# A change to a kernel

A Trainium2 kernel in raw Bass. Each change is traced through the code before it is run; then its result is given, and at the end why.

## The inputs

From the reference program:

~~~python
D_MODEL = 1024
BATCH = 1
SEQ = 512
DEPTH = 2
GRID_W = 64
CTX_LEN = 256
N_EVEN = (DEPTH + 1) // 2
N_ODD = DEPTH // 2
EPS = 1e-6
ML_HEADS = 4
ML_DK = 64
ML_DV = 128
ML_CHUNK = 64
SC_WIDTH = D_MODEL // 2
CONV_K = 3
HYB_SIZES = (ML_HEADS * ML_DK, ML_HEADS * ML_DK, ML_HEADS * ML_DV, ML_HEADS * ML_DV, 4 * ML_HEADS, SC_WIDTH, SC_WIDTH, SC_WIDTH)
HYB_IN = sum(HYB_SIZES)
HYB_OUT = ML_HEADS * ML_DV + SC_WIDTH
ATT_HEADS = 16
KV_HEADS = 4
HEAD_DIM = 64
ATT_IN = (ATT_HEADS + 2 * KV_HEADS) * HEAD_DIM
Q_BLOCK = 128
ROPE_THETA = 10000.0
MLP_HIDDEN = 4 * D_MODEL
MEM_LEN = 256
ROPE_THETA_2 = 500000.0
MLA_HEADS = 8
MLA_NOPE = 64
MLA_ROPE = 32
MLA_V = 64
MLA_Q_LORA = 384
MLA_KV_LORA = 256
DIFF_HEADS = 8
DIFF_D = 64
DIFF_ROT = DIFF_D // 4
MEM_HEADS = 4
MEM_HD = 128
N_BRANCH = 3
D_FF = 4 * D_MODEL
DEEPNORM_ALPHA = (2 * DEPTH) ** 0.25
DEEPNORM_BETA = (8 * DEPTH) ** -0.25
LN_EPS = 1e-5
MLA_OUT = MLA_HEADS * MLA_V
DIFF_QK = DIFF_HEADS * 2 * DIFF_D
def setup_inputs(seed=0):
    out = dict(first_inputs(seed))
    for name, value in second_inputs(seed + 1).items():
        if name != "x":
            out[name + "_2"] = value
    return out
def setup_inputs(seed=0):
    import zlib
    import numpy as np
    out = dict(_drawn_inputs(seed))
    spreads = {}
    factors = {'mlstm_norm_g': 5.931,
     'q_norm_g': 8.0,
     'k_norm_g': 8.0,
     'b_gate_2': 8.0,
     'mla_q_norm_2': 8.0,
     'mla_kv_norm_2': 8.0,
     'mla_w_uq_2': 3.527,
     'diff_lambda_2': 5.394,
     'diff_subln_2': 8.0}
    for name, (base, spread) in spreads.items():
        noise = np.random.default_rng([zlib.crc32(name.encode()), seed]).standard_normal(out[name].shape)
        drawn = base * np.exp(spread * noise) if base else spread * noise
        out[name] = __import__('jax').numpy.asarray(drawn.astype(out[name].dtype))
    for name, factor in factors.items():
        out[name] = (out[name] * factor).astype(out[name].dtype)
    return out
~~~

## The kernel

This version passes the check below. Parts that the changes do not touch are left out, as marked.

~~~python
from contextlib import ExitStack, contextmanager
import concourse.bass as bass
from concourse import mybir
F32, F32R, I32 = mybir.dt.float32, mybir.dt.float32r, mybir.dt.int32
ACT, ALU, AXX, AXXY = mybir.ActivationFunctionType, mybir.AluOpType, mybir.AxisListType.X, mybir.AxisListType.XY
P = 128
D, KT = 1024, 8
CTX, SEQ = 256, 512
TOK = CTX + SEQ
HALF = TOK // 2
X0 = CTX
EPS, LN_EPS = 1e-6, 1e-5
# ... lines 13 to 26 left out
    def next(self, n=1):
        self.k += n
        return self.base + self.k
# ... lines 30 to 34 left out
        self.scored, self.exps_done, self.maxima_ready, self.combined = Count(), Count(), Count(), Count()
        self.high_done, self.low_ready, self.raw_done, self.turned_ready = Count(), Count(), Count(), Count()
        self.operands_ready, self.values_ready = Count(), Count()
# ... lines 38 to 47 left out
    def __init__(self, done, entered, free=None):
        self.done, self.entered, self.free = done, entered, free
        self.at, self.count, self.uses = 0, Count(), [Count() for _ in range(4)]
# ... lines 51 to 67 left out
def repeat(eng, trips, tiles, n_tiles, counts=(), chain=None):
# ... lines 69 to 77 left out
    tiles.at = 0
    eng.sem_inc(tiles.entered, 1)
    with eng.Fori(0, trips) as i:
# ... lines 81 to 83 left out
        if chain:
            eng.wait_ge(chain[0], chain[1].base + chain[1].k)
            assert chain[1].k < chain[2], chain[1].k
            eng.sem_inc(chain[0], chain[2] - chain[1].k)
# ... lines 88 to 90 left out
    tiles.at = 0
    for (c, s), (b, k) in zip(pairs, starts):
        c.base, c.k = b, k + trips * s
def build(nc, a, out, n_blocks, extra):
    with ExitStack() as ctx:
# ... lines 96 to 99 left out
        psum = ctx.enter_context(nc.psum_tensor("psum", [P, 8, 512], F32))
        X = sb("X", [P, KT, TOK])
        Hh, Hl = sb("Hh", [P, KT, TOK], F32R), sb("Hl", [P, KT, TOK], F32R)
        Gh, Gl = sb("Gh", [P, KT, TOK], F32R), sb("Gl", [P, KT, TOK], F32R)
        raw = sb("raw", [P, 2, WORDS])
        Wh, Wl = sb("Wh", [P, 2, WORDS], F32R), sb("Wl", [P, 2, WORDS], F32R)
        M = sb("M", [P, 4096])
        hand = sb("hand", [P, 2, 512])
        Ph, Pl = sb("Ph", [P, 2, 512], F32R), sb("Pl", [P, 2, 512], F32R)
        Qh, Ql = sb("Qh", [P, 512], F32R), sb("Ql", [P, 512], F32R)
        Kh, Kl = sb("Kh", [P, TOK], F32R), sb("Kl", [P, TOK], F32R)
        Vh, Vl = sb("Vh", [P, 6, P], F32R), sb("Vl", [P, 6, P], F32R)
        diag = sb("diag", [P, 4, P])
        S0, S1 = sb("S0", [P, 512]), sb("S1", [P, 512])
# ... lines 114 to 134 left out
        bank_free = [sem(f"bank_free{b}") for b in range(4)]
# ... lines 136 to 138 left out
        for_pe, for_act = sem("for_pe"), sem("for_act")
# ... lines 140 to 146 left out
        scored, exps_done, maxima_ready, combined = sem("scored"), sem("exps_done"), sem("maxima_ready"), sem("combined")
        high_done, low_ready, raw_done, turned_ready = sem("high_done"), sem("low_ready"), sem("raw_done"), sem("turned_ready")
        operands_ready, values_ready = sem("operands_ready"), sem("values_ready")
# ... lines 150 to 193 left out
        def _(pool):
            pool.sem_inc(w_low, 2)
            with pool.Fori(0, n_blocks // 2) as i:
                for s in range(2):
                    pool.wait_ge(w_high, 2 * i + s + 1)
                    for q in range(4):
                        c = slice(q * WORDS // 4, (q + 1) * WORDS // 4)
                        last = pool.tensor_tensor(Wl[:, s, c], raw[:, s, c], Wh[:, s, c].bitcast(F32), ALU.subtract)
# ... lines 202 to 209 left out
    at = 0
# ... lines 211 to 217 left out
        lo, hi = max(t0, p0), min(t0 + n, p0 + pn)
# ... lines 219 to 227 left out
def latent_scratch(v):
    M = v["M"]
# ... lines 230 to 236 left out
def norm_scratch(v, at):
    M = v["M"]
# ... lines 239 to 251 left out
def act_program(nc, block, v, n_blocks, extra):
    X, M, hand, raw, Wh, psum, vec, lvec, sc, tab = (v[n] for n in ("X", "M", "hand", "raw", "Wh", "psum", "vec", "lvec", "sc", "tab"))
    S0, S1, D32 = v["S0"], v["S1"], v["D32"]
    handed, hand_free, a_chain, for_act = v["handed"], v["hand_free"], v["a_chain"], v["for_act"]
    @block.scalar
    def _(act):
# ... lines 258 to 309 left out
        def shifted_layer_norm(bcol, residual):
# ... lines 311 to 314 left out
            for k in range(KT):
                act.wait_ge(for_act, wants.next())
                bias = v["lvec"][:, bcol + k:bcol + k + 1]
                act.activation(v["Hh"][:, k, X0:TOK], scaled[k % 4], ACT.Identity, bias=bias).then_inc(handed, 1)
# ... lines 319 to 323 left out
        def shifted_rms(segs, layer, which, at=1024):
# ... lines 325 to 358 left out
        act.sem_inc(hand_free, 2)
# ... lines 360 to 377 left out
        for h in range(ML_HEADS):
            point = used_beside_ada(2, point)
            point = used_beside_ada(2, point)
            for group, n in ((0, CTX), (1, SEQ)):
                tiles.skip(2)
                for kt, dirs in ML_KEYS[group]:
                    act.wait_ge(for_act, wants.next())
                    for d in dirs:
                        lo, hi, dg = ml_range(group, kt, d)
                        S, j = (S0, 0) if d == "f" else (S1, 1)
                        bias = dict(bias=v["acol"][:, j, kt, h:h + 1])
# ... lines 389 to 419 left out
        diff_counts = DiffCounts()
# ... lines 421 to 436 left out
        act.sem_inc(v["exps_done"], 2)
# ... lines 438 to 443 left out
def second_act(act, v, tiles, used, used_centred, give, from_bank, loop, l, mlp, shifted_layer_norm, wants,
               next_weights, diff_counts):
    lvec, sc, psum = v["lvec"], v["sc"], v["psum"]
    def gate_from(b, i, m):
        at = LVEC["b_gate"] + i * KT + m
        from_bank(b, SEQ, ACT.Sigmoid, bias=lvec[:, at:at + 1])
    def gate(i, m):
# ... lines 451 to 475 left out
    from_bank(tiles.look(act), 4, ACT.Sqrt, scale=1.0 / 256, bias=sc[:, 60:61])
# ... lines 477 to 487 left out
    memory_act(act, v, tiles, next_weights, gate, diff_counts)
# ... lines 489 to 495 left out
def attention_views(v):
    flat = v["stage"].rearrange("p s c -> p (s c)")
    exps = [flat[:, 1536 * s:1536 * (s + 1)] for s in range(2)]
    k32, k2 = v["tab"][:, 0:TOK], v["tab"][:, TOK:2 * TOK]
    M = v["M"]
    q_raw, q_sq = ([M[:, (t + j) * SEQ:(t + j + 1) * SEQ] for j in range(2)] for t in (2, 4))
    v_raw = M[:, 6 * SEQ:6 * SEQ + TOK]
    soft = v["ada_sum"][:, 0, :]
    root_q = [[soft[:, 20 + 16 * p + 8 * t:28 + 16 * p + 8 * t] for t in range(2)] for p in range(2)]
    return exps, k32, k2, q_raw, q_sq, v_raw, soft[:, 12:14], soft[:, 14:16], soft[:, 16:18], soft[:, 52:66], root_q
def key_rows(wide, narrow, i, qt):
    q = slice(qt % 2 * P, (qt % 2 + 1) * P)
    return wide[:, 4 * i:4 * i + 4, q] if i < 2 else narrow[:].rearrange("p k (a q) -> p (k a) q", a=2)[:, :, q]
def attention_act(act, v, tiles, next_weights, counts):
    psum, vec = v["psum"], v["vec"]
# ... lines 511 to 519 stand in the diff
    def high_weights(u):
        for i in range(3):
            b = tiles.look(act)
            act.activation(key_rows(Gh, Ph, i, u % 4), psum[:, b, :].rearrange("p (k q) -> p k q", q=P),
                           ACT.Copy).then_inc(v["high_done"], 1)
    def high_output(g, t, half):
        b = tiles.look(act)
        mine, q = slice(64 * (g % 2), 64 * (g % 2) + 64), slice(X0 + 256 * half, X0 + 256 * half + 256)
        for a in range(2):
            act.activation(Gh[64 * a:64 * a + 64, 2 * g + t, q], psum[mine, b, 256 * a:256 * a + 256],
                           ACT.Copy).then_inc(v["high_done"], 1)
    def keys():
        for j in range(2):
            b = tiles.look(act)
            c = slice(j * HALF, (j + 1) * HALF)
            act.activation(k32[:, c], psum[:, b, 0:HALF], ACT.Copy)
            act.activation(k2[:, c], psum[:, b, 0:HALF], ACT.Square).then_inc(v["raw_done"], 1)
        next_weights()
    def queries(t):
        b = tiles.look(act)
        act.activation(q_raw[t], psum[:, b, :], ACT.Copy, scale=vec[:, VEC["qg"]:VEC["qg"] + 1])
# ... lines 541 to 547 left out
    def root(n):
        b = tiles.look(act)
        act.activation(roots[:, 0:n], psum[:, b, 0:n], ACT.Sqrt, scale=1.0 / 64, bias=v["sc"][:, 60:61]).then_inc(v["roots_done"], 1)
    def high_keys():
        act.activation(Kh[:], k32, ACT.Copy).then_inc(v["high_done"], 1)
    def high_queries(t):
        act.activation(Qh[:], q_raw[t], ACT.Copy).then_inc(v["high_done"], 1)
# ... lines 555 to 610 left out
def latent_act(act, v, tiles, from_bank, next_weights, gate_from, gate, counts):
    psum, X, stage, soft, S0 = (v[n] for n in ("psum", "X", "stage", "soft", "S0"))
    root_q = latent_scratch(v)[4]
    Hh, Gh, Kh, Qh, Vh = (v[n] for n in ("Hh", "Gh", "Kh", "Qh", "Vh"))
    def exps(n):
        s, j = n % 3, n % 2
        act.wait_ge(v["maxima_ready"], counts.maxima_ready.next())
# ... lines 618 to 624 left out
    def keys_and_raw_values(head):
        b = tiles.look(act)
        r = 4 + 2 * (head % 2)
        act.activation(Kh[0:64, 0:SEQ], psum[0:64, b, :], ACT.Copy).then_inc(v["high_done"], 1)
        act.activation(X[:, r:r + 2, 0:CTX], psum[:, b, :].rearrange("p (a t) -> p a t", t=CTX), ACT.Copy).then_inc(v["raw_done"], 1)
    def high_queries():
        act.wait_ge(v["turned_ready"], counts.turned_ready.next())
        act.activation(Qh[0:96, :], S0[0:96, :], ACT.Copy).then_inc(v["high_done"], 1)
# ... lines 633 to 639 left out
    def high_output(head):
        b = tiles.look(act)
        rows = slice(64 * (head % 2), 64 * (head % 2) + 64)
        act.activation(Gh[rows, head // 2, X0:TOK], psum[64:128, b, :], ACT.Copy).then_inc(v["high_done"], 1)
# ... lines 644 to 654 left out
    from_bank(tiles.look(act), 4, ACT.Sqrt, scale=1.0 / 384, bias=v["sc"][:, 60:61])
# ... lines 656 to 661 left out
        more, before = h < 7, h > 0
# ... lines 663 to 676 left out
        for qt in range(4):
# ... lines 678 to 687 left out
def diff_act(act, v, tiles, next_weights, gate_from, counts):
    psum, X, stage, soft, S0, S1 = (v[n] for n in ("psum", "X", "stage", "soft", "S0", "S1"))
    Hh, Gh, Kh, Qh, Vh = (v[n] for n in ("Hh", "Gh", "Kh", "Qh", "Vh"))
    def halves(x):
        return x.rearrange("p (a t) -> p a t", t=CTX)
    def exps(n):
        s, j = n % 3, n % 2
        act.wait_ge(v["maxima_ready"], counts.maxima_ready.next())
        for c in range(2):
            last = act.activation(stage[:, s, c * SEQ:(c + 1) * SEQ], psum[:, 4 + 2 * j + c, :], ACT.Exp,
                                  bias=soft[:, 4 * j + c:4 * j + c + 1], accum_out=soft[:, 4 * j + 2 + c:4 * j + 3 + c])
        last.then_inc(v["exps_done"], 1)
    def take_raw(c, scale=1.0):
        b = tiles.look(act)
        act.activation(X[:, 2 * c:2 * c + 2, 0:CTX], halves(psum[:, b, :]), ACT.Copy, scale=scale).then_inc(v["raw_done"], 1)
# ... lines 703 to 707 left out
    def high_turned(c):
        act.wait_ge(v["turned_ready"], counts.turned_ready.next())
        act.activation(halves((Qh[:], Kh[:, 0:SEQ])[c]), X[:, 2 * c:2 * c + 2, 0:CTX], ACT.Copy).then_inc(v["high_done"], 1)
# ... lines 711 to 716 left out
    def high_memory():
        act.activation(halves(Qh[:]), X[:, 0:2, 0:CTX], ACT.Copy).then_inc(v["high_done"], 1)
        act.activation(Kh[:, 0:CTX], X[:, 2, 0:CTX], ACT.Copy).then_inc(v["high_done"], 1)
    def output():
        b = tiles.look(act)
        act.activation(S0[:], psum[:, b, :], ACT.Copy)
        act.activation(S1[:], psum[:, b, :], ACT.Square).then_inc(v["output_done"], 1)
    def roots():
        b = tiles.look(act)
        act.activation(soft[:, 8:12], psum[:, b, 0:4], ACT.Sqrt, scale=1.0 / P, bias=v["sc"][:, 61:62]).then_inc(v["roots_done"], 1)
    def high_output(head):
        act.wait_ge(v["scaled"], counts.scaled.next())
        act.activation(Gh[:, head, X0:TOK], S0[:], ACT.Copy).then_inc(v["high_done"], 1)
    for h in range(8):
        more, before = h < 7, h > 0
# ... lines 732 to 774 left out
def memory_act(act, v, tiles, next_weights, gate, counts):
    psum, X, stage, soft, sc = (v[n] for n in ("psum", "X", "stage", "soft", "sc"))
    Hh, Gh, Kh, Qh, Vh = (v[n] for n in ("Hh", "Gh", "Kh", "Qh", "Vh"))
    def exps(h):
        for i in range(2):
            act.wait_ge(v["maxima_ready"], counts.maxima_ready.next())
            for a in range(2):
                c, q = 4 * (h % 2) + 2 * i + a, 2 * i + a
                last = act.activation(stage[:, h % 3, q * CTX:(q + 1) * CTX], psum[:, 4 + 2 * (h % 2) + i, a * CTX:(a + 1) * CTX], ACT.Exp,
                                      bias=soft[:, c:c + 1], accum_out=sc[:, 20 + c:21 + c])
# ... lines 785 to 787 left out
    def high_queries():
        b = tiles.look(act)
        act.activation(Qh[:], psum[:, b, :], ACT.Copy, scale=P ** -0.5).then_inc(v["high_done"], 1)
# ... lines 791 to 825 left out
def pe_program(nc, block, v, n_blocks):
    Hh, Hl, Gh, Gl, Wh, Wl = (v[n] for n in ("Hh", "Hl", "Gh", "Gl", "Wh", "Wl"))
    Ph, Pl, Qh, Ql, Kh, Kl, Vh, Vl = (v[n] for n in ("Ph", "Pl", "Qh", "Ql", "Kh", "Kl", "Vh", "Vl"))
    psum, S0, S1, M, tab, diag, onesr = (v[n] for n in ("psum", "S0", "S1", "M", "tab", "diag", "onesr"))
    ones, bones, ident, rot0, rot1, rot2 = (v[n] for n in ("ones", "bones", "ident", "rot0", "rot1", "rot2"))
    @block.tensor
    def _(pe):
        tiles = Tiles(v["tile_done"], v["loops_entered"], v["bank_free"])
        n_block, low, ready, acc = [0], Count(2), Count(), Count()
        p_slot = [0]
        def weights(width=P):
            s = n_block[0] % 2
            n_block[0] += 1
            pe.wait_ge(v["w_low"], low.next())
# ... lines 840 to 877 left out
        H, G = (Hh, Hl), (Gh, Gl)
# ... lines 879 to 882 left out
        def spread(bank, diag):
            wait_ready()
            pe.matmul(psum[:, bank, :], ones, diag, start=True, stop=True).then_inc(v["spread_done"], 1)
# ... lines 886 to 891 left out
        def layer_stats():
# ... lines 893 to 896 left out
            column_sums(b, 4, S1).then_inc(v["tile_done"], 1)
# ... lines 898 to 900 left out
        def rms_stats(segs, at=1024):
# ... lines 902 to 941 left out
        def ada_products(q):
            b = tiles.take(pe)
            for j in range(2):
# ... lines 945 to 954 left out
                for k in range(KT):
                    rows = slice(32 * (k % 4), 32 * (k % 4) + 32)
# ... lines 957 to 990 left out
        for h in range(ML_HEADS):
# ... lines 992 to 1003 left out
            for group, g0, n in ((0, 0, CTX), (1, X0, SEQ)):
# ... lines 1005 to 1009 left out
                total = sum(len(dirs) for _, dirs in steps)
                pe.wait_ge(v["acc_free"], acc.next())
                def values(kt, d, count):
# ... lines 1013 to 1017 left out
                    c, first, last = slice(lo, hi), d not in started, count
# ... lines 1019 to 1021 left out
                    pe.matmul(psum[:, 6 + j, c], onesr[:], Pl[:, s, c], start=False, stop=last).then_inc(v["acc_done"], 1)
# ... lines 1023 to 1052 left out
        diff_counts = DiffCounts()
# ... lines 1054 to 1095 left out
def attention_pe(pe, v, tiles, weights, project, project_first, mm3, exact, counts):
    psum, hand, ident, ones, bones, rot0 = (v[n] for n in ("psum", "hand", "ident", "ones", "bones", "rot0"))
    H, G, Ph, Pl = (v["Hh"], v["Hl"]), (v["Gh"], v["Gl"]), v["Ph"], v["Pl"]
    Qh, Ql, Kh, Kl, Vh, Vl = (v[n] for n in ("Qh", "Ql", "Kh", "Kl", "Vh", "Vl"))
    exp, k32, k2, q_raw, q_sq, v_raw = attention_views(v)[:6]
    keys_scaled = Count()
    def scores(g, u):
# ... lines 1103 to 1105 left out
        if u % 4 == 0:
            pe.wait_ge(v["operands_ready"], counts.operands_ready.next())
        for c in range(2):
            k = slice(c * HALF, (c + 1) * HALF)
            for i, (x, y) in enumerate(((Qh, Kh), (Qh, Kl), (Ql, Kh))):
                for a in range(2):
                    rows = slice(64 * a, 64 * a + 64)
                    mm = pe.matmul(psum[:, 4 + 2 * a + c, 0:HALF], x[rows, q], y[rows, k], start=i == 0, stop=i == 2)
                    if i == 2:
                        mm.then_inc(v["scored"], 1)
    def turned_weights(u):
        for i in range(3):
            b = tiles.take(pe)
            if i == 0:
                pe.wait_ge(v["combined"], counts.combined.next(2))
# ... lines 1121 to 1130 left out
        dst = psum[:, b, :].rearrange("p (a q) -> p a q", a=2)
# ... lines 1132 to 1145 left out
        at = 0
# ... lines 1147 to 1150 left out
        for qt in range(4):
# ... lines 1152 to 1216 left out
def latent_pe(pe, v, tiles, weights, project, mm3, exact, cq, n_block, query_sums, counts):
    psum, X, stage, S0, ident, rot1 = (v[n] for n in ("psum", "X", "stage", "S0", "ident", "rot1"))
    Hh, Hl, Qh, Ql, Kh, Kl, Vh, Vl = (v[n] for n in ("Hh", "Hl", "Qh", "Ql", "Kh", "Kl", "Vh", "Vl"))
    Ph, Pl, Wh, Wl = (v[n] for n in ("Ph", "Pl", "Wh", "Wl"))
    def scores(n):
        j = n % 2
        pe.wait_ge(v["exps_done"], counts.exps_done.next())
        for c in range(2):
            q = slice((2 * j + c) * P, (2 * j + c + 1) * P)
            mm3(psum[:, 4 + 2 * j + c, :], (Qh[0:96, q], Ql[0:96, q]), (Kh[0:96, 0:SEQ], Kl[0:96, 0:SEQ]),
                True, True).then_inc(v["scored"], 1)
# ... lines 1228 to 1247 left out
        for tt in range(4):
            mm = pe.transpose(psum[:, b, tt * P:(tt + 1) * P], X[:, 4 + 2 * (head % 2) + tt // 2, tt % 2 * P:(tt % 2 + 1) * P], ident)
        mm.then_inc(v["tile_done"], 1)
    def turned_weights(n):
        for c in range(2):
            b = tiles.take(pe)
            pe.wait_ge(v["combined"], counts.combined.next())
# ... lines 1255 to 1262 left out
        dst = psum[:, b, :].rearrange("p (a t) -> p a t", a=2)
# ... lines 1264 to 1275 left out
    for h in range(8):
        more, before = h < 7, h > 0
        pe.wait_ge(v["operands_ready"], counts.operands_ready.next())
# ... lines 1279 to 1301 left out
def diff_pe(pe, v, tiles, weights, project, mm3, exact, counts):
    psum, X, stage, S1, diag = (v[n] for n in ("psum", "X", "stage", "S1", "diag"))
    Hh, Hl, Qh, Ql, Kh, Kl, Vh, Vl = (v[n] for n in ("Hh", "Hl", "Qh", "Ql", "Kh", "Kl", "Vh", "Vl"))
    ones, ident, rot2 = v["ones"], v["ident"], v["rot2"]
    def scores(n):
        j, q = n % 2, slice(n % 4 * P, (n % 4 + 1) * P)
        pe.wait_ge(v["exps_done"], counts.exps_done.next())
        for i, (x, y) in enumerate(((Qh, Kh), (Qh, Kl), (Ql, Kh))):
            for c in range(2):
                rows = slice(64 * c, 64 * c + 64)
                mm = pe.matmul(psum[:, 4 + 2 * j + c, :], x[rows, q], y[rows, 0:SEQ], start=i == 0, stop=i == 2)
                if i == 2:
                    mm.then_inc(v["scored"], 1)
    def turned_weights(n, b=None):
        b = tiles.take(pe) if b is None else b
        pe.wait_ge(v["combined"], counts.combined.next())
# ... lines 1318 to 1326 left out
        for tt in range(4):
# ... lines 1328 to 1333 left out
        dst = psum[:, b, :].rearrange("p (a t) -> p a t", a=2)
# ... lines 1335 to 1340 left out
        for qt in range(4):
# ... lines 1342 to 1348 left out
    def values_around(n):
        (turned, turned_use), (b, use) = tiles.reserve(), tiles.reserve()
        pe.wait_ge(v["bank_free"][b], use)
        w = weights()
        for k in range(KT):
            if k == KT // 2:
                pe.wait_ge(v["bank_free"][turned], turned_use)
# ... lines 1356 to 1363 left out
        for tt in range(2):
# ... lines 1365 to 1372 left out
    for h in range(8):
        more, before = h < 7, h > 0
        pe.wait_ge(v["operands_ready"], counts.operands_ready.next())
# ... lines 1376 to 1403 left out
def memory_pe(pe, v, tiles, weights, project, mm3, counts):
    psum, X, stage, ident = (v[n] for n in ("psum", "X", "stage", "ident"))
    H, G = (v["Hh"], v["Hl"]), (v["Gh"], v["Gl"])
    Qh, Ql, Kh, Kl, Vh, Vl = (v[n] for n in ("Qh", "Ql", "Kh", "Kl", "Vh", "Vl"))
    def scores(h):
        pe.wait_ge(v["operands_ready"], counts.operands_ready.next())
        pe.wait_ge(v["exps_done"], counts.exps_done.next())
        for i in range(2):
# ... lines 1412 to 1414 left out
            mm.then_inc(v["scored"], 1)
    def turned_weights(h):
        for i in range(2):
            b = tiles.take(pe)
            pe.wait_ge(v["combined"], counts.combined.next(2))
# ... lines 1420 to 1428 left out
        dst = psum[:, b, :].rearrange("p (a t) -> p a t", a=2)
# ... lines 1430 to 1436 left out
        for tt in range(2):
# ... lines 1438 to 1456 left out
def branch(pe, tools, H, G, paired, between=None):
    tiles, weights, project, wait_ready, mm3, psum, tile_done = tools
    for m in range(0, KT, 2):
        begun = m == 0 and between
# ... lines 1461 to 1465 left out
        if begun:
# ... lines 1467 to 1469 left out
            def half(w, j):
# ... lines 1471 to 1492 left out
def dve_program(nc, block, v, a, out):
    X, M, tab, hand, psum, S0, S1 = (v[n] for n in ("X", "M", "tab", "hand", "psum", "S0", "S1"))
    Hh, Hl, Gh, Gl, Kh, Kl, Qh, Ql, Vh, Vl, Ph, Pl = (v[n] for n in ("Hh", "Hl", "Gh", "Gl", "Kh", "Kl", "Qh", "Ql", "Vh", "Vl", "Ph", "Pl"))
# ... lines 1496 to 1499 left out
    def _(dve):
# ... lines 1501 to 1504 left out
        def do(ins):
            ins.then_inc(chain_sem, 1)
            dve.wait_ge(chain_sem, chain.next())
        def tt(dst, x, y, op):
            do(dve.tensor_tensor(dst, x, y, op))
        def ts(dst, x, s0, op0, s1=None, op1=None):
            do(dve.tensor_scalar(dst, x, s0, s1, op0, op1) if op1 else dve.tensor_scalar(dst, x, s0, None, op0))
        def stt(dst, x, s, y, op0, op1):
            do(dve.scalar_tensor_tensor(out=dst, in0=x, scalar=s, in1=y, op0=op0, op1=op1))
        def cp(dst, x):
            do(dve.tensor_copy(dst, x))
        def split(hi, lo, x):
            cp(hi, x)
            tt(lo, x, hi.bitcast(F32), ALU.subtract)
        def split_to(hi, lo, x):
            ts(hi, x, 1.0, ALU.mult)
            tt(lo, x, hi.bitcast(F32), ALU.subtract)
# ... lines 1522 to 1524 left out
            slot[0] += 1
            return hand[p, s, 0:n]
        def give_back():
            dve.sem_inc(v["hand_free"], 1)
        def look():
            b = tiles.look(dve)
# ... lines 1531 to 1536 stand in the diff
            dve.sem_inc(v["for_act"], 1)
        def loop(trips, n_tiles, n_hand, n_pv=0, links=512, more=()):
            return repeat(dve, trips, tiles, n_tiles, [(took, n_hand), (pv, n_pv)] + list(more), (chain_sem, chain, links))
        def rstd_of(dst, n, p=slice(0, P)):
            do(dve.reciprocal(dst, take(n, p)))
            give_back()
        def bank_rstd(dst, n):
# ... lines 1544 to 1546 left out
        def add_squares(k, segs):
            for S, (t0, n) in zip((S0, S1), segs):
# ... lines 1549 to 1554 left out
        def rms(segs, layer, which, at=1024):
# ... lines 1556 to 1704 left out
        dve.sem_inc(v["acc_done"], 2)
        dve.sem_inc(v["acc_free"], 1)
# ... lines 1707 to 1719 left out
        def sum_ada(q):
# ... lines 1721 to 1723 left out
            dve.sem_inc(v["ada_summed"], 1)
# ... lines 1725 to 1781 left out
        for h in range(ML_HEADS):
# ... lines 1783 to 1799 left out
            for group, g0, n in ((0, 0, CTX), (1, X0, SEQ)):
# ... lines 1801 to 1833 left out
                dve.sem_inc(v["acc_free"], 1)
# ... lines 1835 to 1857 left out
            for j, (t0_, n) in enumerate(ALL_SEGS):
                b = look()
                for lo, hi, c in parts_of(t0_, n):
                    off = 1 if c == 1 else 3
                    tt(cu[:, lo + off:hi + off], psum[:, b, lo - t0_:hi - t0_], (S0, S1)[j][:, lo - t0_:hi - t0_], ALU.mult)
# ... lines 1863 to 1865 left out
            for p0, pn, c in PARTS:
# ... lines 1867 to 1869 left out
                ts(yy, cu[:, off - 1:off - 1 + pn], w[0], ALU.mult)
                stt(yy, cu[:, off:off + pn], w[1], yy, ALU.mult, ALU.add)
                stt(yy, cu[:, off + 1:off + 1 + pn], w[2], yy, ALU.mult, ALU.add)
            for t0_, n in ALL_SEGS:
# ... lines 1874 to 1877 left out
                split(Gh[:, 4 + h, t0_:t0_ + n], Gl[:, 4 + h, t0_:t0_ + n], yy)
                ada(point)
                point += 1
        for_pe()
        add_gated_squared(ALL_SEGS, 2)
        rms(ALL_SEGS, 0, 1)
        mlp(ALL_SEGS, 5)
        add_gated_squared(ALL_SEGS, 5)
# ... lines 1886 to 1892 stand in the diff
            ang, q = v["stage"][:, j, 0:SEQ], v["stage"][:, j, SEQ:2 * SEQ]
            ts(ang, M[:, 512:1024], vec[:, VEC["inv"] + j:VEC["inv"] + j + 1], ALU.mult)
            ts(q, ang, 1.0 / TWO_PI, ALU.mult)
            ts(q, q, ROUND, ALU.add)
            ts(q, q, ROUND, ALU.subtract)
        def reduced(j):
            ang, q = v["stage"][:, j, 0:SEQ], v["stage"][:, j, SEQ:2 * SEQ]
            for part in TWO_PI_PARTS:
                stt(ang, q, -part, ang, ALU.mult, ALU.add)
            ts(ang, ang, PI_BELOW, ALU.min, -PI_BELOW, ALU.max)
            for_act()
        def quarter_turned(j):
            ang = v["stage"][:, j, 0:SEQ]
            dve.wait_ge(v["sines"], 2 * j + 1)
            stt(ang, ang, -1.0, ang, ALU.mult, ALU.max)
            ts(ang, ang, -1.0, ALU.mult, TWO_PI / 4, ALU.add)
            for_act()
        def signed(j):
            sine = tab[:, (2 * j + 1) * SEQ:(2 * j + 2) * SEQ]
            ts(sine, sine, vec[:, VEC["sign"] + j:VEC["sign"] + j + 1], ALU.mult)
# ... lines 1913 to 1939 left out
        dve.sem_inc(v["layer_used"], 1)
        diff_counts.exps_done.next(2)
        with loop(2, SECOND_TILES, 192 + 2 * KT - 72 - 32 + 3 - 8, 0, links=8192, more=diff_counts.per_layer("dve") + [(spread, 7)]) as l:
            dve.wait_ge(v["layer_loaded"], 64 + 16 * l)
            kv, kv_sq, q_sq, kv_diag, root_q, root_kv = latent_scratch(v)
            cosM, sinM, cosD, sinD = (tab[:, t * SEQ:(t + 1) * SEQ] for t in range(4))
            neg_lam, gain = sc[:, 18:19], sc[:, 19:20]
# ... lines 1947 to 2002 left out
            def gate(b=None):
# ... lines 2004 to 2007 left out
            def branch(n, begun, beside=None):
                for m in range(0, KT, 2):
                    es = begun if m == 0 else None
                    if not es:
                        gates = [look(), look()]
                    for j in range(2):
# ... lines 2014 to 2018 left out
                        else:
                            tt(S0[:], psum[:, b, :], e, ALU.mult)
                            tt(dst, dst, S0[:], ALU.add)
                        give_back()
                        free(b)
                        if not es:
# ... lines 2025 to 2034 stand in the diff
            for m in range(KT):
                split(Gh[:, m, X0:TOK], Gl[:, m, X0:TOK], M[:, m * SEQ:(m + 1) * SEQ])
                for_pe()
            for m in range(KT):
                b = look()
                stt(X[:, m, X0:TOK], X[:, m, X0:TOK], ALPHA, psum[:, b, :], ALU.mult, ALU.add)
                free(b)
                centred_sums(m)
            layer_norm(LVEC["ln1_g"], LVEC["ln1_b"], True)
            mlp(X_SEGS, None)
            for m in range(KT):
                add_gated(m, X_SEGS, None)
# ... lines 2047 to 2053 stand in the diff
    cosA, sinA = M[:, 0:SEQ], M[:, SEQ:2 * SEQ]
# ... lines 2055 to 2090 stand in the diff
            dve.wait_ge(v["raw_done"], counts.raw_done.next())
            free(b)
    def inverse_roots(g, t):
        b = look()
        dve.wait_ge(v["roots_done"], counts.roots_done.next())
        free(b)
        n = 14 if t == 0 else 8
        do(dve.reciprocal(roots[:, 0:n], roots[:, 0:n]))
        ts(root_q[g % 2][t], roots[:, n - 8:n], 64 ** -0.5, ALU.mult)
        if t == 0:
            dve.tensor_tensor(diag, ident.unsqueeze(1).broadcast_to([P, 6, P]), roots[:, 0:6].unsqueeze(2).broadcast_to([P, 6, P]),
                              ALU.mult).then_inc(v["diag_ready"], 1)
    def scale_keys():
        for j in range(2):
            b = look()
            k = k32[:, j * HALF:(j + 1) * HALF]
            stt(k, k, vec[:, VEC["kg"]:VEC["kg"] + 1], psum[:, b, 0:HALF], ALU.mult, ALU.mult)
            free(b)
# ... lines 2109 to 2125 stand in the diff
            high()
            tt(Vl[:, c:c + n, :], psum[:, b, 0:n * P].rearrange("p (k d) -> p k d", d=P), Vh[:, c:c + n, :].bitcast(F32), ALU.subtract)
            free(b)
        dve.sem_inc(v["values_ready"], 1)
    raw_taken(2)
    raw_taken()
# ... lines 2132 to 2135 left out
    turn(k32[:, X0:TOK])
    turn(q_raw[0])
    dve.sem_inc(v["turned_ready"], 1)
    inverse_roots(0, 1)
    low_keys()
    low_queries(0)
    low_values()
    for g in range(4):
        more = g < 3
        for u in range(8):
# ... lines 2146 to 2160 left out
            if u == 0:
                turn(q_raw[1])
# ... lines 2163 to 2166 left out
            if more:
# ... lines 2168 to 2174 left out
                if u == 5:
                    turn(k32[:, X0:TOK])
                if u == 6:
                    turn(q_raw[0])
                    inverse_roots(g + 1, 1)
                    if g == 1:
# ... lines 2181 to 2187 stand in the diff
    sinM, cosM, sinD, cosD = tables
    def maxima(n):
        j = n % 2
        dve.wait_ge(v["scored"], counts.scored.next(2))
        largest = soft[:, 4 * j:4 * j + 2]
        do(dve.tensor_reduce(largest, psum[:, 4 + 2 * j:6 + 2 * j, :], AXX, ALU.max, negate=True))
        dve.tensor_tensor(largest, largest, root_q[:, 2 * j:2 * j + 2], ALU.mult).then_inc(v["maxima_ready"], 1)
    def divide(n):
# ... lines 2196 to 2198 left out
        do(dve.reciprocal(over, over))
        for c in range(2):
            e = stage[:, s, c * SEQ:(c + 1) * SEQ]
            dve.tensor_scalar(e, e, over[:, c:c + 1], None, ALU.mult).then_inc(v["combined"], 1)
    def high():
        dve.wait_ge(v["high_done"], counts.high_done.next())
    def raw_done():
        dve.wait_ge(v["raw_done"], counts.raw_done.next())
    def raw_queries():
        b = look()
        raw_done()
        free(b)
# ... lines 2211 to 2231 stand in the diff
        tt(Vl[:, 0:4, :], psum[:, b, :].rearrange("p (a d) -> p a d", d=P), Vh[:, 0:4, :].bitcast(F32), ALU.subtract)
        free(b)
        dve.sem_inc(v["values_ready"], 1)
    def low_weights(qt):
# ... lines 2236 to 2249 stand in the diff
        b = look()
        tt(twin(2), psum[:, b, :].rearrange("p (a t) -> p a t", t=CTX), sinD.rearrange("p (a t) -> p a t", t=CTX), ALU.mult)
        free(b)
        tt(twin(c), twin(c), cosD.rearrange("p (a t) -> p a t", t=CTX), ALU.mult)
        tt(twin(c), twin(c), twin(2), ALU.add)
        dve.sem_inc(v["turned_ready"], 1)
    def low_twin(c):
        high()
        hi, lo = (x.rearrange("p (a t) -> p a t", t=CTX) for x in ((Qh[:], Ql[:]), (Kh[:, 0:SEQ], Kl[:, 0:SEQ]))[c])
        tt(lo, twin(c), hi.bitcast(F32), ALU.subtract)
    def twin_operands():
        low_twin(0)
        low_twin(1)
        dve.sem_inc(v["operands_ready"], 1)
    raw_queries()
    raw_queries()
    query_roots()
# ... lines 2267 to 2274 stand in the diff
        more, before = h < 7, h > 0
        maxima(2 * h)
        maxima(2 * h + 1)
        divide(2 * h)
        if more:
            raw_queries()
        divide(2 * h + 1)
        if not more:
            begun.append(gate())
        if before:
            low_output(h - 1)
        if more:
            rotate()
            low_keys()
# ... lines 2289 to 2291 left out
        for qt in range(4):
            low_weights(qt)
        dve.sem_inc(v["low_ready"], 1)
    raw_queries()
    for_pe()
    low_output(7)
    for_pe()
    begun.append(gate())
    rotate_twin(0)
# ... lines 2301 to 2307 stand in the diff
        return x.rearrange("p (a t) -> p a t", t=CTX)
    sinD, cosD = (halves(x) for x in tables)
    turned = X[:, 4:6, 0:CTX]
    diag = v["diag"][:]
    def maxima(n):
        j = n % 2
        dve.wait_ge(v["scored"], counts.scored.next(2))
        dve.tensor_reduce(soft[:, 4 * j:4 * j + 2], psum[:, 4 + 2 * j:6 + 2 * j, :], AXX, ALU.max,
                          negate=True).then_inc(v["maxima_ready"], 1)
    def combine(n):
# ... lines 2318 to 2320 left out
        do(dve.reciprocal(over, over))
        tt(over[:, 1:2], over[:, 1:2], neg_lam, ALU.mult)
        first, second = stage[:, s, 0:SEQ], stage[:, s, SEQ:2 * SEQ]
        ts(first, first, over[:, 0:1], ALU.mult)
        dve.scalar_tensor_tensor(out=first, in0=second, scalar=over[:, 1:2], in1=first, op0=ALU.mult,
                                 op1=ALU.add).then_inc(v["combined"], 1)
    def high():
        dve.wait_ge(v["high_done"], counts.high_done.next())
# ... lines 2329 to 2344 stand in the diff
        tt(raw, raw, turned, ALU.add)
        dve.sem_inc(v["turned_ready"], 1)
    def low_turned(c):
        high()
        hi, lo = ((Qh[:], Ql[:]), (Kh[:, 0:SEQ], Kl[:, 0:SEQ]))[c]
        tt(halves(lo), X[:, 2 * c:2 * c + 2, 0:CTX], halves(hi).bitcast(F32), ALU.subtract)
    def low_memory():
        high()
        tt(halves(Ql[:]), X[:, 0:2, 0:CTX], halves(Qh[:]).bitcast(F32), ALU.subtract)
        high()
        tt(Kl[:, 0:CTX], X[:, 2, 0:CTX], Kh[:, 0:CTX].bitcast(F32), ALU.subtract)
    def low_values(b, n=4):
        high()
        tt(Vl[:, 0:n, :], psum[:, b, 0:n * P].rearrange("p (a d) -> p a d", d=P), Vh[:, 0:n, :].bitcast(F32), ALU.subtract)
        free(b)
        dve.sem_inc(v["values_ready"], 1)
    def diag_of_roots(b):
# ... lines 2362 to 2364 left out
        do(dve.reciprocal(roots, roots))
        dve.tensor_tensor(diag, ident.unsqueeze(1).broadcast_to([P, 4, P]), roots.unsqueeze(2).broadcast_to([P, 4, P]),
                          ALU.mult).then_inc(v["diag_ready"], 1)
    def scale_output(b):
        stt(S0[:], S0[:], gain, psum[:, b, :], ALU.mult, ALU.mult)
        free(b)
        dve.sem_inc(v["scaled"], 1)
# ... lines 2372 to 2374 left out
    def operands_complete():
        dve.sem_inc(v["operands_ready"], 1)
    for h in range(8):
        more, before = h < 7, h > 0
# ... lines 2379 to 2418 left out
        else:
            low_memory()
            operands_complete()
            first = gate()
# ... lines 2423 to 2435 left out
def memory_dve(dve, v, look, free, do, tt, ts, stt, gate, for_pe, counts):
    psum, stage, soft, sc = (v[n] for n in ("psum", "stage", "soft", "sc"))
    Hh, Hl, Gh, Gl, Kh, Kl, Qh, Ql, Vh, Vl = (v[n] for n in ("Hh", "Hl", "Gh", "Gl", "Kh", "Kl", "Qh", "Ql", "Vh", "Vl"))
    def maxima(h):
        for i in range(2):
            c = 4 * (h % 2) + 2 * i
            dve.wait_ge(v["scored"], counts.scored.next())
            dve.tensor_reduce(soft[:, c:c + 2], psum[:, 4 + 2 * (h % 2) + i, :].rearrange("p (a k) -> p a k", k=CTX), AXX, ALU.max,
                              negate=True).then_inc(v["maxima_ready"], 1)
    def divide(h):
# ... lines 2446 to 2448 left out
        for q in range(4):
            e = stage[:, h % 3, q * CTX:(q + 1) * CTX]
            dve.tensor_scalar(e, e, over[:, q:q + 1], None, ALU.mult).then_inc(v["combined"], 1)
    def low(dst, src, hi):
        dve.wait_ge(v["high_done"], counts.high_done.next())
        tt(dst, src, hi.bitcast(F32), ALU.subtract)
    def low_queries():
# ... lines 2456 to 2459 left out
        dve.sem_inc(v["operands_ready"], 1)
    def low_keys():
        b = look()
        low(Kl[:, 0:CTX], psum[:, b, 0:CTX], Kh[:, 0:CTX])
        free(b)
# ... lines 2465 to 2468 left out
    def low_values():
# ... lines 2470 to 2472 left out
        dve.sem_inc(v["values_ready"], 1)
    def low_weights(h, i):
        b = look()
        at = slice(4 * (h % 2) + i, 4 * (h % 2) + 4, 2)
# ... lines 2477 to 2482 left out
    begun = []
    for h in range(4):
# ... lines 2485 to 2495 left out
        dve.sem_inc(v["low_ready"], 1)
# ... lines 2497 to 2508 left out
def weight_blocks(w):
    import numpy as np
    def block(m, cols, rows=slice(None), width=P):
# ... lines 2512 to 2549 left out
    for l in range(2):
# ... lines 2551 to 2571 left out
        first = branch(0, slice(0, 512), True)
# ... lines 2573 to 2670 left out
~~~

## The check

Each version is built for the chip and then run in the instruction-level simulator with its race detector on. The run must end, and the outputs must be finite and agree with the reference within bounds. A version can fail by a data race, a semaphore race, a deadlock, NaN or inf, wrong values, a read of memory that it has not written, or a refusal by the build. The simulator fills memory that was never written with NaN and refuses most reads of bytes that still belong to an earlier tile.

## Change 1, to the kernel above

~~~diff
--- before.py
+++ after.py
@@ -511,9 +511,9 @@
     Gh, Ph, Kh, Qh, Vh = (v[n] for n in ("Gh", "Ph", "Kh", "Qh", "Vh"))
     exp, k32, k2, q_raw, q_sq, v_raw, neg, bias, total, roots, root_q = attention_views(v)
     def exps(g, u):
-        act.wait_ge(v["maxima_ready"], counts.maxima_ready.next())
         t, qt = u // 4, u % 4
         for a in range(2):
+            act.wait_ge(v["maxima_ready"], counts.maxima_ready.next())
             e = exp[u % 2][:, TOK * a:TOK * (a + 1)].rearrange("p (c k) -> p c k", c=2)
             act.activation(e, psum[:, 4 + 2 * a:6 + 2 * a, 0:HALF], ACT.Exp, scale=root_q[g % 2][t][:, 2 * qt + a:2 * qt + a + 1],
                            bias=bias[:, a:a + 1], accum_out=total[:, a:a + 1]).then_inc(v["exps_done"], 1)
@@ -1531,6 +1531,8 @@
             return b
         def free(b):
             dve.sem_inc(v["bank_free"][b], 1)
+        def tt_last(b, dst, x, y, op):
+            dve.tensor_tensor(dst, x, y, op).then_inc(v["bank_free"][b], 1)
         def for_pe():
             dve.sem_inc(v["for_pe"], 1)
         def for_act():
@@ -1886,7 +1888,7 @@
         rms(ALL_SEGS, 1, 0)
         dve.wait_ge(v["layer_loaded"], 16)
         diff_counts = DiffCounts()
-        attention_dve(dve, v, look, free, do, tt, ts, stt, diff_counts)
+        attention_dve(dve, v, look, free, do, tt, tt_last, ts, stt, diff_counts)
         for_pe()
         for_act()
         def angles(j):
@@ -2025,10 +2027,10 @@
                             free(gates[j])
                     if beside and m == 0:
                         beside()
-            begun, twin_operands = latent_dve(dve, v, look, free, do, tt, ts, (sinM, cosM, sinD, cosD), root_q,
+            begun, twin_operands = latent_dve(dve, v, look, free, do, tt, tt_last, ts, (sinM, cosM, sinD, cosD), root_q,
                                               lambda: inverse_roots(root_q), gate, for_pe, diff_counts)
             branch(0, begun, twin_operands)
-            begun = diff_dve(dve, v, look, free, do, tt, ts, stt, (sinD, cosD), neg_lam, gain, gate, for_pe, diff_counts)
+            begun = diff_dve(dve, v, look, free, do, tt, tt_last, ts, stt, (sinD, cosD), neg_lam, gain, gate, for_pe, diff_counts)
             branch(1, begun)
             begun = memory_dve(dve, v, look, free, do, tt, ts, stt, gate, for_pe, diff_counts)
             branch(2, begun)
@@ -2047,7 +2049,7 @@
                 centred_sums(m)
             layer_norm(LVEC["ln2_g"], LVEC["ln2_b"], False)
             dve.sem_inc(v["layer_used"], 1)
-def attention_dve(dve, v, look, free, do, tt, ts, stt, counts):
+def attention_dve(dve, v, look, free, do, tt, tt_last, ts, stt, counts):
     psum, vec, S0, ident, M = (v[n] for n in ("psum", "vec", "S0", "ident", "M"))
     Gh, Gl, Ph, Pl, Kh, Kl, Qh, Ql, Vh, Vl = (v[n] for n in ("Gh", "Gl", "Ph", "Pl", "Kh", "Kl", "Qh", "Ql", "Vh", "Vl"))
     exp, k32, k2, q_raw, q_sq, v_raw, neg, bias, total, roots, root_q = attention_views(v)
@@ -2055,36 +2057,42 @@
     diag = v["hand"][:].rearrange("p s c -> p (s c)")[:, 0:TOK].rearrange("p (b q) -> p b q", q=P)
     def maxima(g, u):
         t, qt = u // 4, u % 4
-        dve.wait_ge(v["scored"], counts.scored.next(4))
         for a in range(2):
+            dve.wait_ge(v["scored"], counts.scored.next(3 if a == 0 else 1))
             do(dve.tensor_reduce(neg[:, a:a + 1], psum[:, 4 + 2 * a:6 + 2 * a, 0:HALF], AXXY, ALU.max, negate=True))
-        tt(bias, neg, root_q[g % 2][t][:, 2 * qt:2 * qt + 2], ALU.mult)
-        dve.sem_inc(v["maxima_ready"], 1)
+            dve.tensor_tensor(bias[:, a:a + 1], neg[:, a:a + 1], root_q[g % 2][t][:, 2 * qt + a:2 * qt + a + 1],
+                              ALU.mult).then_inc(v["maxima_ready"], 1)
     def combine(u):
         dve.wait_ge(v["exps_done"], counts.exps_done.next(2))
         do(dve.reciprocal(total, total))
         for a in range(2):
             e = exp[u % 2][:, TOK * a:TOK * (a + 1)]
-            ts(e, e, total[:, a:a + 1], ALU.mult)
-            dve.sem_inc(v["combined"], 1)
+            dve.tensor_scalar(e, e, total[:, a:a + 1], None, ALU.mult).then_inc(v["combined"], 1)
     def high(n=1):
         dve.wait_ge(v["high_done"], counts.high_done.next(n))
     def low_weights(u):
         for i in range(3):
             b = look()
             high()
-            tt(key_rows(Gl, Pl, i, u % 4), psum[:, b, :].rearrange("p (k q) -> p k q", q=P),
-               key_rows(Gh, Ph, i, u % 4).bitcast(F32), ALU.subtract)
-            free(b)
+            low, bank = key_rows(Gl, Pl, i, u % 4), psum[:, b, :].rearrange("p (k q) -> p k q", q=P)
+            if i < 2:
+                tt_last(b, low, bank, key_rows(Gh, Ph, i, u % 4).bitcast(F32), ALU.subtract)
+            else:
+                tt(low, bank, key_rows(Gh, Ph, i, u % 4).bitcast(F32), ALU.subtract)
+        free(b)
         dve.sem_inc(v["low_ready"], 1)
     def low_output(g, t, half):
         b = look()
         mine, q = slice(64 * (g % 2), 64 * (g % 2) + 64), slice(X0 + 256 * half, X0 + 256 * half + 256)
         high(2)
-        for a in range(2):
-            rows = slice(64 * a, 64 * a + 64)
-            tt(Gl[rows, 2 * g + t, q], psum[mine, b, 256 * a:256 * a + 256], Gh[rows, 2 * g + t, q].bitcast(F32), ALU.subtract)
-        free(b)
+        rows = slice(0, 64), slice(64, P)
+        dve.tensor_tensor(Gl[rows[0], 2 * g + t, q], psum[mine, b, 0:256], Gh[rows[0], 2 * g + t, q].bitcast(F32), ALU.subtract)
+        low, bank, hi = Gl[rows[1], 2 * g + t, q], psum[mine, b, 256:512], Gh[rows[1], 2 * g + t, q].bitcast(F32)
+        if (g, t, half) == (3, 1, 1):
+            tt(low, bank, hi, ALU.subtract)
+            free(b)
+        else:
+            tt_last(b, low, bank, hi, ALU.subtract)
     def raw_taken(n=1):
         for _ in range(n):
             b = look()
@@ -2109,17 +2117,15 @@
         dve.sem_inc(v["keys_scaled"], 1)
     def turn(x):
         b = look()
-        tt(S0[:], psum[:, b, :], sinA, ALU.mult)
-        free(b)
+        tt_last(b, S0[:], psum[:, b, :], sinA, ALU.mult)
         tt(x, x, cosA, ALU.mult)
         tt(x, x, S0[:], ALU.add)
     def low_keys():
         high()
-        tt(Kl[:], k32, Kh[:].bitcast(F32), ALU.subtract)
+        dve.tensor_tensor(Kl[:], k32, Kh[:].bitcast(F32), ALU.subtract)
     def low_queries(t):
         high()
-        tt(Ql[:], q_raw[t], Qh[:].bitcast(F32), ALU.subtract)
-        dve.sem_inc(v["operands_ready"], 1)
+        dve.tensor_tensor(Ql[:], q_raw[t], Qh[:].bitcast(F32), ALU.subtract).then_inc(v["operands_ready"], 1)
     def low_values():
         for c, n in ((0, 4), (4, 2)):
             b = look()
@@ -2181,7 +2187,7 @@
                         raw_taken(2)
     low_weights(7)
     low_output(3, 1, 1)
-def latent_dve(dve, v, look, free, do, tt, ts, tables, root_q, query_roots, gate, for_pe, counts):
+def latent_dve(dve, v, look, free, do, tt, tt_last, ts, tables, root_q, query_roots, gate, for_pe, counts):
     psum, stage, soft, S0, S1 = (v[n] for n in ("psum", "stage", "soft", "S0", "S1"))
     Hh, Hl, Gh, Gl, Kh, Kl, Qh, Ql, Vh, Vl = (v[n] for n in ("Hh", "Hl", "Gh", "Gl", "Kh", "Kl", "Qh", "Ql", "Vh", "Vl"))
     X = v["X"]
@@ -2211,21 +2217,23 @@
     def rotate():
         b = look()
         r = slice(64, 96)
-        tt(S1[r, :], psum[r, b, :], sinM[r, :], ALU.mult)
-        free(b)
+        tt_last(b, S1[r, :], psum[r, b, :], sinM[r, :], ALU.mult)
         tt(S0[r, :], S0[r, :], cosM[r, :], ALU.mult)
         tt(S0[r, :], S0[r, :], S1[r, :], ALU.add)
         dve.sem_inc(v["turned_ready"], 1)
-    def low_keys():
+    def low_keys(first=False):
         b = look()
         high()
         raw_done()
-        tt(Kl[0:64, 0:SEQ], psum[0:64, b, :], Kh[0:64, 0:SEQ].bitcast(F32), ALU.subtract)
-        free(b)
+        if first:
+            tt(Kl[0:64, 0:SEQ], psum[0:64, b, :], Kh[0:64, 0:SEQ].bitcast(F32), ALU.subtract)
+            free(b)
+            dve.sem_inc(v["operands_ready"], 1)
+        else:
+            tt_last(b, Kl[0:64, 0:SEQ], psum[0:64, b, :], Kh[0:64, 0:SEQ].bitcast(F32), ALU.subtract)
     def low_queries():
         high()
-        tt(Ql[0:96, :], S0[0:96, :], Qh[0:96, :].bitcast(F32), ALU.subtract)
-        dve.sem_inc(v["operands_ready"], 1)
+        dve.tensor_tensor(Ql[0:96, :], S0[0:96, :], Qh[0:96, :].bitcast(F32), ALU.subtract).then_inc(v["operands_ready"], 1)
     def low_values():
         b = look()
         high()
@@ -2236,14 +2244,20 @@
         b = look()
         high()
         at = (slice(None), slice(qt // 2, KT, 2), slice(qt % 2 * P, (qt % 2 + 1) * P))
-        tt(Hl[at], psum[:, b, :].rearrange("p (a q) -> p a q", q=P), Hh[at].bitcast(F32), ALU.subtract)
-        free(b)
+        if qt < 3:
+            tt_last(b, Hl[at], psum[:, b, :].rearrange("p (a q) -> p a q", q=P), Hh[at].bitcast(F32), ALU.subtract)
+        else:
+            tt(Hl[at], psum[:, b, :].rearrange("p (a q) -> p a q", q=P), Hh[at].bitcast(F32), ALU.subtract)
+            free(b)
     def low_output(head):
         b = look()
         high()
         rows = slice(64 * (head % 2), 64 * (head % 2) + 64)
-        tt(Gl[rows, head // 2, X0:TOK], psum[64:128, b, :], Gh[rows, head // 2, X0:TOK].bitcast(F32), ALU.subtract)
-        free(b)
+        if head < 7:
+            tt_last(b, Gl[rows, head // 2, X0:TOK], psum[64:128, b, :], Gh[rows, head // 2, X0:TOK].bitcast(F32), ALU.subtract)
+        else:
+            tt(Gl[rows, head // 2, X0:TOK], psum[64:128, b, :], Gh[rows, head // 2, X0:TOK].bitcast(F32), ALU.subtract)
+            free(b)
     def twin(c):
         return X[:, 2 * c:2 * c + 2, 0:CTX]
     def rotate_twin(c):
@@ -2267,8 +2281,7 @@
     rotate()
     high()
     tt(Ql[0:96, :], S0[0:96, :], Qh[0:96, :].bitcast(F32), ALU.subtract)
-    low_keys()
-    dve.sem_inc(v["operands_ready"], 1)
+    low_keys(True)
     raw_queries()
     begun = []
     for h in range(8):
@@ -2301,7 +2314,7 @@
     rotate_twin(1)
     low_values()
     return begun, twin_operands
-def diff_dve(dve, v, look, free, do, tt, ts, stt, tables, neg_lam, gain, gate, for_pe, counts):
+def diff_dve(dve, v, look, free, do, tt, tt_last, ts, stt, tables, neg_lam, gain, gate, for_pe, counts):
     psum, X, stage, soft, S0, ident = (v[n] for n in ("psum", "X", "stage", "soft", "S0", "ident"))
     Hh, Hl, Gh, Gl, Kh, Kl, Qh, Ql, Vh, Vl = (v[n] for n in ("Hh", "Hl", "Gh", "Gl", "Kh", "Kl", "Qh", "Ql", "Vh", "Vl"))
     def halves(x):
@@ -2329,16 +2342,17 @@
     def low_weights(qt, b):
         high()
         at = (slice(None), slice(qt // 2, KT, 2), slice(qt % 2 * P, (qt % 2 + 1) * P))
-        tt(Hl[at], psum[:, b, :].rearrange("p (a q) -> p a q", q=P), Hh[at].bitcast(F32), ALU.subtract)
-        free(b)
-        if qt == 3:
+        if qt < 3:
+            tt_last(b, Hl[at], psum[:, b, :].rearrange("p (a q) -> p a q", q=P), Hh[at].bitcast(F32), ALU.subtract)
+        else:
+            tt(Hl[at], psum[:, b, :].rearrange("p (a q) -> p a q", q=P), Hh[at].bitcast(F32), ALU.subtract)
+            free(b)
             dve.sem_inc(v["low_ready"], 1)
     def raw_taken(b):
         dve.wait_ge(v["raw_done"], counts.raw_done.next())
         free(b)
     def turned_part(b):
-        tt(turned, halves(psum[:, b, :]), sinD, ALU.mult)
-        free(b)
+        tt_last(b, turned, halves(psum[:, b, :]), sinD, ALU.mult)
     def rotate(c):
         raw = X[:, 2 * c:2 * c + 2, 0:CTX]
         tt(raw, raw, cosD, ALU.mult)
~~~

### Trace

1. The hunks, in order.
   - ACT `exps`: the `maxima_ready` wait moves inside `for a`, so there are two waits per `u`.
   - `tt_last` is new: an unchained `tensor_tensor` whose completion increments `bank_free[b]`.
   - The calls and signatures of `attention_dve`, `latent_dve` and `diff_dve` gain `tt_last`.
   - Attention: `maxima` waits for `scored` in steps of 3 and 1, and its product carries `maxima_ready` per column. `combine` carries `combined` on its instructions. `low_weights`, `low_output`, `turn`, `low_keys` and `low_queries` lose chain waits.
   - Latent: `rotate`, `low_keys(first)`, `low_queries`, `low_weights` and `low_output`.
   - Diff: `low_weights` and `turned_part`.

2. Argument order. Attention passes `tt, tt_last, ts, stt, diff_counts` into `tt, tt_last, ts, stt, counts`. Latent passes `tt, tt_last, ts, (tables), root_q, lambda, gate, for_pe, diff_counts`, which matches its signature. Diff matches as well. `tt_last` is defined beside `free`, before all three calls. Memory and its call are both unchanged.

3. Is the third `scored` increment the right one? PE runs `for c`, then `for i`, then `for a`, and increments at `i == 2`. The order is (c0,a0), (c0,a1), (c1,a0), (c1,a1), so the third covers banks 4 and 5 in full. The Trainium skill's TensorE page says matmuls complete in program order, row tiles included. The a=0 reduce reads banks `4:6` and the matmul still open writes bank 7. The a=1 reduce waits for one more, 4 in all, and reads 6 and 7. For u=1 the waits are 7 and 8; the last unit of 32 ends at 128. The totals equal those of `next(4)`.

4. `maxima_ready` totals. DVE gives two per unit and ACT takes two: 1,2 for unit 0, 33,34 for unit 16, 63,64 for unit 31. ACT's `counts` object carries 64 on into the latent part, where one increment meets one wait. Attention stands before `loop(2, ...)`, so no per-trip constant covers it.

5. Can ACT and DVE meet in a bank? After `maxima_ready` 1, ACT reads banks 4 and 5 while DVE reduces 6 and 7 and PE may finish 7; no wrong pair shares a bank, since DVE waits for the fourth `scored`. ACT's a=1 pass waits for the product that follows the chained a=1 reduce. The next `scores` writes banks 4 to 7; its wait stands in left-out lines 1103 to 1105. `exps_done` for a=1 now implies both reduces, and `combine` counts two per unit, so a wait for the pair remains sufficient.

6. Small columns. `neg[:, a]` is written under `do` before the product reads it, so the same-engine read-after-write is fenced. The a=1 reduce may overlap the a=0 product, but they touch columns 1 and 0. `bias[:, 0]` is rewritten in the next unit only after new `scored` increments, which stand behind that unit's scores. Could ACT overwrite `total` while `combine` still reads it without a wait? The next `maxima` performs a `do` reduce before giving `maxima_ready`; DVE is strict FIFO, so its completion covers the earlier `tensor_scalar`.

7. `combine`: the reciprocal is chained, then two in-place scalings on disjoint `TOK` halves each increment on completion. PE's `combined.next(2)` at `i == 0` covers both. The increment is now attached to the producer, which the PSUM page asks for.

8. Attention `low_weights`, run by hand. i=0 and i=1 free their banks by `tt_last`. i=2 runs chained `tt`, and the `free(b)` after the loop uses the i=2 bank. That makes three frees for three looks, each bank once. `low_ready` follows the chained i=2, behind both earlier subtractions in FIFO order.

9. Could a sequencer `free(b)` overtake a pending attached increment on the same bank? A second free of `b` needs `look()` to see a new tile there, and PE takes that bank only after waiting for the earlier free. So the two increments cannot be outstanding together.

10. Attention `low_output`: two writes, rows 0 to 63 and 64 to 127 of `Gl`, both reading bank `b`; the second frees it. FIFO completion covers the first read. `Gl` is also weight scratch through `key_rows`, but in columns 0 to 255 (`q` ends at 256), whereas the output begins at `X0` = 256. PE needs the outputs after `for_pe()`, which follows the (3,1,1) case, chained through `tt`. Operand partitions are unchanged.

11. `turn`: `S0` is written unchained, then `tt(x, x, cosA)` is chained, then `S0` is read. Does the second instruction fence the first? Its completion is waited for and it stands later in FIFO, so `S0` has landed. `rotate` has the same shape with `S1[r]`. `turned_part` writes `turned`, and `rotate(c)` in diff begins with chained `tt(raw, raw, cosD)` before adding `turned`. Its call site is left out, but the product must precede `rotate` for the add to have meaning.

12. `low_keys` in attention has no signal. PE's only gate is `operands_ready`, now on `low_queries`' instruction behind it. At the first use the order is `low_keys(); low_queries(0)`. The loop's calls are left out, but only `low_queries` signals operands. The sources `k32` and `q_raw` are rewritten by ACT for a later group, past PE tiles; the exact place in the loop is not printed. Nearly every later DVE step, `maxima` included, holds a chain wait, so a gap would need a bare signal directly behind.

13. Latent start: `low_keys(True)` chains, frees and signals, as the removed line did, after the chained `Ql`. Later heads run `low_keys()` with `tt_last`; `low_queries` (in left-out lines) then completes with `operands_ready`. PE waits for this at the head of each `h` before projecting anew, so `S0`, read by the unchained subtraction, is safe from the next raw queries.

14. Latent `low_weights`: qt 0 to 2 attached, qt 3 chained and then `low_ready`. Diff has the same split, with `low_ready` inside the qt 3 branch. Latent `low_output`: heads 0 to 6 attached, head 7 chained before `for_pe()`. One free per look holds throughout.

15. Chain count: fewer links per trip. `repeat` waits for `base + k` and adds `chain[2] - chain[1].k`, both computed from the actual count, and the assertion bounds `k` only from above. The padding adapts.

16. Weighing: no printed line breaks an order or a count. The riskiest new access is the unchained `Kl` write in `low_keys`, read by PE. It is closed by `then_inc(v["operands_ready"], 1)` on the following DVE instruction. Next is the early read of banks 4 and 5, closed by `counts.scored.next(3 if a == 0 else 1)` against PE's c, i, a order. What risk remains lies in the left-out call sites of the attention and diff loops. The forecast is a pass.

Verdict before the run: it passes the check (chance of passing: 88 in 100).

### Result

The version passed the check. It also gave the right result on a Trainium2 chip.

## Why change 1 passed

A near version failed with a data race:

~~~text
RaceCondition: Single-core race (core 0)
READ(Gl) without proper synchronization with prior op WRITE(Gl) which is DVE instruction #1536, but this READ is only synchronized with DVE instructions through #1535.
Prior Instruction I-23681 : DVE TensorTensor wait:S[high_done]>=144 out=[dt.float32r@Gl_set+5888:[[6144, 64], [1, 256]]] in=[dt.float32@psum_set+262144:[[4096, 64], [1, 256]], dt.float32@Gh_set+5888:[[6144, 64], [1, 256]]] op=AluOpType.subtract 
[cut]
~~~

From that version to this one:

~~~diff
--- before.py
+++ after.py
@@ -2088,5 +2088,10 @@
         rows = slice(0, 64), slice(64, P)
         dve.tensor_tensor(Gl[rows[0], 2 * g + t, q], psum[mine, b, 0:256], Gh[rows[0], 2 * g + t, q].bitcast(F32), ALU.subtract)
-        tt_last(b, Gl[rows[1], 2 * g + t, q], psum[mine, b, 256:512], Gh[rows[1], 2 * g + t, q].bitcast(F32), ALU.subtract)
+        low, bank, hi = Gl[rows[1], 2 * g + t, q], psum[mine, b, 256:512], Gh[rows[1], 2 * g + t, q].bitcast(F32)
+        if (g, t, half) == (3, 1, 1):
+            tt(low, bank, hi, ALU.subtract)
+            free(b)
+        else:
+            tt_last(b, low, bank, hi, ALU.subtract)
     def raw_taken(n=1):
         for _ in range(n):
@@ -2217,9 +2222,14 @@
         tt(S0[r, :], S0[r, :], S1[r, :], ALU.add)
         dve.sem_inc(v["turned_ready"], 1)
-    def low_keys():
+    def low_keys(first=False):
         b = look()
         high()
         raw_done()
-        tt_last(b, Kl[0:64, 0:SEQ], psum[0:64, b, :], Kh[0:64, 0:SEQ].bitcast(F32), ALU.subtract)
+        if first:
+            tt(Kl[0:64, 0:SEQ], psum[0:64, b, :], Kh[0:64, 0:SEQ].bitcast(F32), ALU.subtract)
+            free(b)
+            dve.sem_inc(v["operands_ready"], 1)
+        else:
+            tt_last(b, Kl[0:64, 0:SEQ], psum[0:64, b, :], Kh[0:64, 0:SEQ].bitcast(F32), ALU.subtract)
     def low_queries():
         high()
@@ -2272,6 +2282,5 @@
     high()
     tt(Ql[0:96, :], S0[0:96, :], Qh[0:96, :].bitcast(F32), ALU.subtract)
-    low_keys()
-    dve.sem_inc(v["operands_ready"], 1)
+    low_keys(True)
     raw_queries()
     begun = []
~~~

The place most easily broken is where a bare `dve.sem_inc` follows a `tensor_tensor` that carries no chain wait. A `sem_inc` is run by the sequencer, and the PSUM page says a sequencer instruction waits only for prior instructions to be dispatched, not completed.

The last attention output is such a place. After `low_output(3, 1, 1)` the body of `attention_dve` ends, and the caller runs `for_pe()`, a bare `dve.sem_inc(v["for_pe"], 1)`. This version keeps `tt(low, bank, hi, ALU.subtract)` for `(g, t, half) == (3, 1, 1)`, so the chain wait holds the sequencer until `Gl` has landed.

In the near version every case used `tt_last`, which signals only `bank_free[b]`. Its message names a DVE TensorTensor subtract writing `Gl` from PSUM, 64 partitions by 256 columns, and a READ(Gl) ordered only through DVE instruction #1535, one short of #1536. The offsets place it: `Gl_set+5888` is 7 × 768 + 512, so `Gl[0:64, 7, 512:768]`, and `psum_set+262144` is 64 × 4096, so partitions 64 to 127, columns 0 to 255 of bank 0. That is the first subtraction of `low_output(3, 1, 1)`, which carries no increment in either version; the chained second one covers it, since DVE is FIFO. The reader is not printed; likely it is a PE matmul released by `for_pe()`.

The second repaired place has the same form: the bare `operands_ready` after `low_keys()` at the latent start. The message does not mention `Kl`, so no run shown here bears out a failure there. Here `low_keys(True)` chains before it signals.

The trace in hindsight. The forecast was right. Step 10 decided it, naming `for_pe()` behind the chained (3,1,1) case; step 13 did the same for `low_keys(True)`, and step 12 stated the danger, "a bare signal directly behind".

Step 16 ranks the attention `Kl` write as riskiest; the near version's run shows the (3,1,1) `Gl` write was the sharper place, though the line cited for `Kl` does close it. 

Steps 5, 11, 12 and 13 leaned in part on left-out lines: PE's wait in `scores`, the diff call sites of `rotate`, the attention loop's calls, and the latent loop's `low_queries`. The pass settles those doubts for the simulator's check, and the chip run gave the right result.

To carry over. Where a chained instruction's completion wait is replaced by an increment on the instruction itself, look at every call of each helper: if the next signal to the reader is a bare `sem_inc` and no later chained instruction stands in between, that write still needs a completion wait or an explicit drain.
